# A change to a kernel

A Trainium2 kernel in Tile. Each change is traced through the code before it is run; then its result is given, and at the end why.

## The inputs

From the reference program:

~~~python
D_MODEL = 1024
BATCH = 1
SEQ = 256
DEPTH = 1
HEAD_DIM = 64
N_Q_HEADS = 8
N_KV_HEADS = 2
Q_REP = N_Q_HEADS // N_KV_HEADS
ATTN_WIDTH = N_Q_HEADS * HEAD_DIM
KV_WIDTH = N_KV_HEADS * HEAD_DIM
WINDOW = 128
ATTN_BLOCK = 128
N_GMLP_GROUPS = 8
GMLP_WIDTH = D_MODEL - ATTN_WIDTH
GMLP_GROUP_DIM = GMLP_WIDTH // N_GMLP_GROUPS
CHUNK = 128
MIX_WIDTH = ATTN_WIDTH + GMLP_WIDTH
IN_WIDTH = ATTN_WIDTH + 2 * KV_WIDTH + 2 * GMLP_WIDTH
N_EXPERTS = 32
TOP_K = 4
D_FF = D_MODEL
SWIGLU_LIMIT = 7.0
SWIGLU_ALPHA = 1.702
MOE_BLOCK = 128
LN_EPS = 1e-5
DEEPNORM_ALPHA = (2.0 * DEPTH) ** 0.25
DEEPNORM_BETA = (8.0 * DEPTH) ** -0.25
NEG_INF = -1e30
RWKV_HEADS = 8
RWKV_WIDTH = RWKV_HEADS * HEAD_DIM
MOBA_HEADS = 8
MOBA_WIDTH = MOBA_HEADS * HEAD_DIM
DECAY_LORA = 64
AAA_LORA = 64
GATE_LORA = 160
MOBA_BLOCK = 256
MOBA_TOPK = 3
Q_CHUNK = 64
ROT_DIM = HEAD_DIM // 4
ROPE_THETA = 500000.0
D_FF_2 = 2816
CONV_WIDTH = 3
NORM_EPS = 1e-6
GN_EPS = 64e-5
N_BRANCH = 2
def setup_inputs(seed=0):
    out = dict(first_inputs(seed))
    for name, value in second_inputs(seed + 1).items():
        if name != "x":
            out[name + "_2"] = value
    return out
def setup_inputs(seed=0):
    import zlib
    import numpy as np
    out = dict(_drawn_inputs(seed))
    spreads = {}
    factors = {'b_in': 3.254,
     'sinks': 8.0,
     'ln_v_g': 5.522,
     'ln_v_b': 8.0,
     'b_spatial': 3.985,
     'b_router': 3.525,
     'b_gate': 8.0,
     'b_up': 8.0,
     'b_down': 4.965,
     'norm1_g_2': 4.241,
     'w_decay_up_2': 8.0,
     'aaa_bias_2': 4.257,
     'rwkv_k_k_2': 35.88,
     'rwkv_k_a_2': 3.127,
     'rwkv_ln_g_2': 64.0,
     'rwkv_ln_b_2': 63.68,
     'q_norm_g_2': 22.34,
     'k_norm_g_2': 79.735,
     'norm2_g_2': 14.282,
     'ffn_conv_b_2': 22.184}
    for name, (base, spread) in spreads.items():
        noise = np.random.default_rng([zlib.crc32(name.encode()), seed]).standard_normal(out[name].shape)
        drawn = base * np.exp(spread * noise) if base else spread * noise
        out[name] = jnp.asarray(drawn.astype(out[name].dtype))
    for name, factor in factors.items():
        out[name] = (out[name] * factor).astype(out[name].dtype)
    return out
~~~

## The kernel

This version passes the check below. Parts that the changes do not touch are left out, as marked.

~~~python
import math
from contextlib import ExitStack
import numpy as np
import concourse.bacc as bacc
import concourse.bass as bass
import concourse.tile as tile
from concourse import bass_utils, mybir
from concourse._compat import with_exitstack
from concourse.masks import make_identity
F32 = mybir.dt.float32
F32R = mybir.dt.float32r
BF = mybir.dt.bfloat16
# ... lines 13 to 52 left out
class Net:
# ... lines 54 to 58 left out
        self.after = {}
# ... lines 60 to 166 left out
    def front(self, fctx):
# ... lines 168 to 249 left out
        self.after = {0: after_kv, 2: after_q, 4: after_g, 7: after_wo}
# ... lines 251 to 350 left out
            S.activation(st[:, 2], st[:, 2], AF.Exp)
        def normalise(i):
            t, cs = groups[i]
            n, nk = len(cs), 128 * (t + 1)
            sb, st = P[i], ST[i]
            V.tensor_tensor(st[:, 3], st[:, 3], st[:, 2], op=OP.add)
            V.reciprocal(st[:, 3], st[:, 3])
            for s in range(2):
                (G if s else V).tensor_tensor(sb[:, s], sb[:, s], st[:, 3, s, :, None].to_broadcast([128, n, nk]),
                                              op=OP.mult)
        def trp(i):
            t, cs = groups[i]
            n = len(cs)
            for s in range(2):
                pt = bank("s", [128, n, t + 1, 128])
                for j in range(n):
                    for b in range(t + 1):
                        self.tr(pt[:, j, b, :], P[i][:, s, j, b * 128:(b + 1) * 128])
                (S.copy if s else V.tensor_copy)(P[i][:, s], pt.rearrange("p j b q -> p j (b q)"))
        def pv(i, dst):
            t, cs = groups[i]
            n = len(cs)
            po = bank("mm", [128, n, 128])
            for j, c in enumerate(cs):
                for b in range(t + 1):
                    for s in range(2):
                        self.mm(po[64 * s:64 * s + 64, j, :], v[:, b, 64 * (c // 2):64 * (c // 2) + 64],
                                P[i][:, s, j, b * 128:(b + 1) * 128], start=b == 0, stop=b == t)
            evict_parts([x[:, cs[0]:cs[-1] + 1, t * 128:(t + 1) * 128] for x in dst], po)
        gx = carve(2, 1024, (NT, 512))
        uT = carve(3, 1024, (4, T))
        def gate_half(pg, i):
            w = self.parts("g")
            for kk in range(2):
                k = 2 * i + kk
                for t in range(NT):
                    self.product(pg[t], [x[:, k, t * 128:(t + 1) * 128] for x in xp], [x[:, kk, :] for x in w],
                                 k == 0, k == KC - 1)
            freed()
        def u_chunk(c):
            S.activation(uT[:, c, :], channels("u"), AF.Gelu_apprx_tanh, bias=bqs[:, 6 + c:7 + c])
        for i in range(3):
            scores(i)
        r = self.h
        for t in range(NT):
            for n in range(2):
                ns = slice(n * 512, (n + 1) * 512)
                V.scalar_tensor_tensor(r[:, t, ns], self.x[:, t, ns], ALPHA, L["bout"][:, ns], op0=OP.mult, op1=OP.add)
        p = bank("s", [128, 4, 128])
        for gg in range(8):
            self.mm(p[64 * (gg % 2):64 * (gg % 2) + 64, gg // 2, :], self.ones[:, 0:64], wT[:, gg, :])
        for c in range(4):
            V.scalar_tensor_tensor(L["bsb"][:, c], p[:, c], bqs[:, 30 + c:31 + c], L["bsb"][:, c], op0=OP.mult, op1=OP.add)
        pg = [bank("mm", [128, 512]) for _ in range(NT)]
        gate_half(pg, 0)
        normalise(0)
        gate_half(pg, 1)
        normalise(1)
        normalise(2)
        gate_half(pg, 2)
        gate_half(pg, 3)
        trp(0)
        for t in range(NT):
            V.tensor_tensor(gx[:, t], pg[t], L["bg"], op=OP.add)
            S.activation(gx[:, t], gx[:, t], AF.Gelu_apprx_tanh)
        g = gx.rearrange("p t (g d) -> p (t g) d", g=8)
        st = fp.tile([128, 16, 6], F32, name="gst")
        mv = fp.tile([128, 16, 2], F32, name="gmv")
        for j in range(16):
            V.bn_stats(st[:, j, :], g[:, j, :])
        for j in range(16):
            V.bn_aggr(mv[:, j, :], st[:, j, :])
        u_chunk(0)
        trp(1)
        trp(2)
        rs = self.rsqrt(fp, mv[:, :, 1], 16, add=1e-5)
        nb = fp.tile([128, 8], F32, name="gnb")
        V.scalar_tensor_tensor(nb, mv[:, 8:16, 0], -1.0, rs[:, 8:16], op0=OP.mult, op1=OP.mult)
        gt = g[:, 0:8]
        V.tensor_tensor(gt, gt, mv[:, 0:8, 0:1].to_broadcast([128, 8, 64]), op=OP.subtract)
# ... lines 431 to 439 stand in the diff
        through("c1")
        for c0 in (0, 2):
            p = bank("s", [128, 2, NT, 128])
            for c in range(2):
                for t in range(NT):
                    for s in range(2):
                        gg = 2 * (c0 + c) + s
                        self.mm(p[64 * s:64 * s + 64, c, t, :], gx[:, t, 64 * gg:64 * gg + 64], wT[:, gg, :])
            d = carve(0, 256 * c0, (2, NT, 128))
            uv = uT[:, c0:c0 + 2, :]
            for c in range(2):
                V.scalar_tensor_tensor(d[:, c], p[:, c], bqs[:, 26 + c0 + c:27 + c0 + c],
                                       L["bsb"][:, c0 + c, None, :].to_broadcast([128, NT, 128]), op0=OP.mult, op1=OP.add)
            V.tensor_tensor(uv, uv, d.rearrange("p c t s -> p c (t s)"), op=OP.mult)
            evict_parts([x[:, 4 + c0:6 + c0, :] for x in xp], uv)
        through("c0", "c2", "c3", "c4")
        wr = L["wr"]
        wrg = fp.tile([128, KC, NE], F32, name="wrg")
        V.tensor_tensor(wrg, wr, bqs[:, 18:26, None].to_broadcast([128, KC, NE]), op=OP.mult)
        lst = [f2.tile([128, 4, 6], F32, tag="lst", name=self.nm("lst")) for _ in range(NT)]
        pe, le, pl = {}, {}, {}
        def by_experts(key, w, rhs, n, ks=range(KC)):
            if key not in pe:
                pe[key] = bank("s", [128, n])
            for k in ks:
                j = k % 4
                self.mm(pe[key][32 * j:32 * j + 32, :], w[:, k, :], rhs(k), start=k < 4, stop=k >= 4)
            return pe[key]
        cb = fp.tile([128, 2, NE], F32, name="cb")
        hT = fp.tile([128, KC, T], F32, name="hT")
        def evict(t, n, p, q=0, w=512):
            rr = r[:, t, n * 512 + q:n * 512 + q + w]
            V.tensor_tensor(rr, rr, p, op=OP.add)
            for x in range(0, w, 256):
                V.bn_stats(lst[t][:, 2 * n + (q + x) // 256, :], rr[:, x:x + 256])
        def turned(t, c0, n):
            p = bank("s", [128, n, 128])
            for c in range(n):
                self.tr(p[:, c, :], r[:, t, (c0 + c) * 128:(c0 + c + 1) * 128])
            S.copy(hT[:, c0:c0 + n, t * 128:(t + 1) * 128], p)
        def routed(t, c0, n):
            by_experts(t, wrg, lambda k: hT[:, k, t * 128:(t + 1) * 128], 128, range(c0, c0 + n))
            if c0 + n == KC:
                le[t] = f2.tile([128, 128], F32, tag="le", name=self.nm("le"))
                S.copy(le[t], pe[t])
        def logits(t):
            pl[t] = bank("s", [128, NE])
            self.mm(pl[t], le[t], ist)
        def norm(t):
            mv = f2.tile([128, 2], F32, tag="lmv", name=self.nm("lmv"))
            nm = f2.tile([128, 2], F32, tag="lnm", name=self.nm("lnm"))
            V.bn_aggr(mv, lst[t])
            V.tensor_scalar(nm[:, 0:1], mv[:, 0:1], -1.0, None, op0=OP.mult)
            return self.rsqrt(f2, mv[:, 1:2], 1, add=1e-5), nm
        def router(t):
            p, (rs, nm) = pl[t], fac[t]
            q = f2.tile([128, NE], F32, tag="lq", name=self.nm("lq"))
            V.scalar_tensor_tensor(q, cb[:, 1], nm[:, 0:1], p, op0=OP.mult, op1=OP.add)
            V.scalar_tensor_tensor(self.lg[:, t, :], q, rs, cb[:, 0], op0=OP.mult, op1=OP.add)
            V.max(self.top[:, t, :], self.lg[:, t, :])
            V.tensor_tensor(nm[:, 1:2], nm[:, 0:1], rs, op=OP.mult)
        def spread(t):
            rs, nm = fac[t]
            S.activation(self.by_chunks(self.x[:, t, :]), self.by_rows(r[:, t, :]), AF.Identity, scale=rs, bias=nm[:, 1:2])
        def out_half(p, ts, i, w, cs=slice(0, 512)):
            for kk in range(2):
                k = 2 * i + kk
                for t in ts:
                    self.product(p[t], [x[:, k, t * 128:(t + 1) * 128] for x in xp],
                                 [x[:, kk, cs] for x in w], k == 0, k == KC - 1)
        bf, bp = L["bf"], fp.tile([128, 3, 512], BF, name="bp")
        po = [bank("mm", [128, 512]) for _ in range(NT)]
        for i in range(4):
            out_half(po, range(NT), i, self.parts("wo0"))
            freed()
            if i < 3:
                S.copy(bp[:, i], bf)
                if i < 2:
                    V.tensor_tensor(bf, bf, bp[:, i], op=OP.subtract)
            if i == 1:
# ... lines 520 to 1117 left out
    def stream(self):
# ... lines 1119 to 1128 left out
        for key, c0, n in (("lora", 1536, 288), ("k", 512, 512), ("r", 0, 512), ("v", 1024, 512),
                           ("mq", 1824, 512), ("mk", 2336, 512), ("mv", 2848, 512),
# ... lines 1131 to 1211 left out
    def mixer2(self, tctx):
# ... lines 1213 to 1220 left out
            return ps.tile(shape, F32, tag=tag, bufs=BUFS[tag], name=self.nm(tag))
        def pjb(shape):
            return bank("pj", shape)
        omu = mp.tile([128, 15], F32, name="omu")
        mu = self.vcol("rwkv_mu_2", 0, 15)
        G.tensor_scalar(omu, mu, -1.0, 1.0, op0=OP.mult, op1=OP.add)
        oka = mp.tile([128, 4], F32, name="oka")
        G.tensor_scalar(oka, self.vcol("rwkv_k_a_2", 0, 4), -1.0, 1.0, op0=OP.mult, op1=OP.add)
        brk = mp.tile([128, 4, 2], F32, name="brk")
        for p in range(4):
            G.tensor_scalar(brk[:, p, :], self.bones, self.vcol("rwkv_r_k_2", p), None, op0=OP.mult)
        selp = mp.tile([8, 8, 64], F32, tag="X", name="selp")
        G.tensor_copy(selp, self.ident[0:8, 0:8, None].to_broadcast([8, 8, 64]))
        def big(tag, shape=(4, T)):
            return mp.tile([128, *shape], F32, tag=tag, name=self.nm(tag))
        self.warm(bank("s", [128, 128]), self.acc[:, 0, 0:128], WARM[0])
        hpt = [mp.tile([128, KC, T], F32R, tag=f"hT{i}", name=f"h2p{i}") for i in range(2)]
        self.transposed_parts(self.h, hpt, lambda i: bank("pj" if i < 2 else "y", [128, 4, 128]),
                              ((0, 0), (1, 0), (0, 4), (1, 4)))
        z, zl = big("z", (12, T)), big("zl")
        def rproj(nme, j0, chunks, tags, mid={}):
            pb = [bank(tag, [128, T]) for tag in tags]
            for hf in range(4):
                w = self.parts(nme)
                for i, (c0, m) in enumerate(chunks):
                    for kk_ in range(2):
                        k = 2 * hf + kk_
                        self.product(pb[i][:m], [x[:, kk_, c0:c0 + m] for x in w], [x[:, k, :] for x in hpt],
                                     k == 0, k == KC - 1)
                self.freed()
                if hf in mid:
                    mid[hf]()
            for i, (_, m) in enumerate(chunks):
                j = j0 + i
                d = z[:, j] if j < 12 else zl[:, j - 12]
                src = pb[i]
                S.activation(d[:m], src[:m], AF.Copy, scale=omu[:m, j:j + 1])
                V.scalar_tensor_tensor(d[:m, 1:], src[:m, 0:T - 1], mu[:m, j:j + 1], d[:m, 1:],
                                       op0=OP.mult, op1=OP.add)
        four = [(128 * i, 128) for i in range(4)]
        rproj("lora", 12, [(0, 128), (128, 128), (256, 32)], ("s",) * 3)
        S.activation(zl[0:64, 0, :], zl[0:64, 0, :], AF.Tanh)
        sx = mp.tile([128, 2, T], F32, name="sx")
        e1, cs, inc, av, tmp = (big(n) for n in ("e1", "cs", "inc", "av", "tmp"))
        kk, rt = big("kk"), big("rt")
        r, k, v = z[:, 0:4, :], z[:, 4:8, :], z[:, 8:12, :]
        def lora_up(p0):
            pd, pa = bank("s", [128, 2, T]), bank("s", [128, 2, T])
            for i in range(2):
                c = slice((p0 + i) * 128, (p0 + i + 1) * 128)
                self.mm(pd[:, i, :], self.wda[0:64, c], zl[0:64, 0, :])
                self.mm(pa[:, i, :], self.wda[64:128, c], zl[64:128, 0, :])
            for i in range(2):
                S.activation(e1[:, p0 + i, :], pd[:, i, :], AF.Sigmoid, bias=self.vcol("decay_bias_2", p0 + i))
            for i in range(2):
                S.activation(av[:, p0 + i, :], pa[:, i, :], AF.Sigmoid, bias=self.vcol("aaa_bias_2", p0 + i))
            for i in range(2):
                p = p0 + i
                V.tensor_tensor_scan(cs[:, p, :], self.resets, e1[:, p, :], 0.0, op0=OP.mult, op1=OP.add)
        pjy = ("pj", "pj", "y", "y")
        rproj("k", 4, four, pjy, {1: lambda: lora_up(0), 2: lambda: lora_up(2)})
        for p in range(4):
            V.tensor_scalar(kk[:, p, :], k[:, p, :], self.vcol("rwkv_k_k_2", p), None, op0=OP.mult)
        S.activation(tmp, kk, AF.Square)
        S.activation(sx[:, 0, :], zl[:, 1, :], AF.Sigmoid)
        S.activation(sx[0:32, 1, :], zl[0:32, 2, :], AF.Sigmoid)
        V.tensor_tensor(e1, cs, e1, op=OP.subtract)
        rproj("r", 0, four, ("s",) * 4)
        rn, nrm = [], mp.tile([128, 16], F32, name="nrm")
        nT = mp.tile([8, T], F32, name="nT")
        def norms():
            pn = bank("s", [128, NT, 8])
            for t in range(NT):
                for p in range(4):
                    self.mm(pn[:, t, 2 * p:2 * p + 2], tmp[:, p, t * 128:(t + 1) * 128], self.bones)
            V.tensor_copy(nrm, pn.rearrange("p t h -> p (t h)"))
            rn.append(self.rsqrt(mp, nrm, 16, floor=1e-24))
            S.activation(e1, e1, AF.Exp, scale=-KAPPA)
        def norms_turned():
            pn = bank("s", [8, NT, 128])
# ... lines 1301 to 1314 stand in the diff
                self.mm(p[:, i, :], selp[:, 2 * (p0 + i):2 * (p0 + i) + 2, :], nT)
            V.tensor_tensor(kk[:, p0:p0 + 2, :], kk[:, p0:p0 + 2, :], p, op=OP.mult)
        V.scalar_tensor_tensor(av, kk, -1.0, av, op0=OP.mult, op1=OP.mult)
        V.tensor_tensor(k, k, tmp, op=OP.mult)
        V.tensor_tensor(kk, kk, e1, op=OP.mult)
        V.tensor_tensor(av, av, cs, op=OP.mult)
        kt = big("zl")
        V.tensor_tensor(kt, k, cs, op=OP.mult)
        G.tensor_tensor(tmp, r, k, op=OP.mult)
        dend = mp.tile([128, 4, 4], F32, name="dend")
        V.tensor_copy(dend, inc.rearrange("p c (n s) -> p c n s", s=64)[:, :, :, 63])
        dv = dend.rearrange("p c n -> p (c n)")[:, :, None].to_broadcast([128, 16, 64])
        bh, kh = cs, e1
        def ends(E, dst, src):
            E.tensor_tensor(dst.rearrange("p c (n s) -> p (c n) s", s=64), src.rearrange("p c (n s) -> p (c n) s", s=64),
                            dv, op=OP.mult)
        ends(G, kh, kt)
        QK = self.h.rearrange("p t (q h d) -> p t q h d", q=2, d=64)
        MV = mp.tile([128, NT, 512], F32, name="MV")
        qkT = mp.tile([128, 2, 4, T], F32, tag="qkT", name="qkT")
        attT = self.h[:, 0, :].rearrange("p (c t) -> p c t", c=4)
        msq = mp.tile([128, 2, NT * 8], F32, name="msq")
        def tproj(nme, evict, lhs=hpt, nh=4, tag="pj"):
            pb = []
            def step(hf):
                if hf == 0:
                    pb.extend(bank(tag, [128, 512]) for _ in range(NT))
                w = self.parts(nme)
                for t in range(NT):
                    for kk_ in range(2):
                        k = 2 * hf + kk_
                        self.product(pb[t], [x[:, k, t * 128:(t + 1) * 128] for x in lhs], [x[:, kk_, :] for x in w],
                                     k == 0, k == 2 * nh - 1)
                if hf == nh - 1:
                    for t in range(NT):
                        evict(t, pb[t])
                self.freed()
            return [lambda hf=hf: step(hf) for hf in range(nh)]
        def qk_evict(q):
            def f(t, p):
                S.copy(QK[:, t, q], p.rearrange("p (h d) -> p h d", h=8))
                sq = m2.tile([128, 512], F32, tag="PT", name=self.nm("sq"))
                S.activation(sq, p, AF.Square)
                V.tensor_reduce(msq[:, q, 8 * t:8 * t + 8], sq.rearrange("p (h d) -> p h d", h=8), op=OP.add, axis=AX.X)
            return f
        for f in tproj("mq", qk_evict(0)):
            f()
        Mab = big("Mab", (16, 128))
        for t in range(NT):
            ts = slice(t * 128, (t + 1) * 128)
            bb = [bank("s", [128, 4, 128]) for _ in range(2)]
            for p in range(4):
                for s in range(2):
                    rr = slice(64 * s, 64 * s + 64)
                    self.mm(bb[s][:, p, :], av[rr, p, ts], kk[rr, p, ts])
            for s in range(2):
                V.tensor_tensor(Mab[:, 8 * t + s:8 * t + 8:2, :], bb[s],
                                self.mask3[:, 0:1, :].to_broadcast([128, 4, 128]), op=OP.mult)
        sc0 = dr.tile([128, 16, 16], F32, name="sc0")
        sc1 = dr.tile([128, 2, 16, 16], F32, name="sc1")
        sub = big("TA", (1024,))
        LB = sub[:, 0:256].rearrange("p (a b) -> p a b", a=16)
        XB = sub[:, 256:768].rearrange("p (q a b) -> p q a b", q=2, a=16)
        lt = sub[:, 768:768 + 225]
        G.memset(XB[:, 0], 0.0)
        G.memset(XB[:, 0].rearrange("p i c -> p (i c)")[:, 0:256:17], 1.0)
        for j in range(8):
            b = slice(16 * j, 16 * j + 16)
            nc.sync.dma_start(sc0.rearrange("(u b) j t -> b j u t", b=8)[j], Mab[b, :, b])
        nc.sync.dma_start(LB, sc0)
        AW = mp.tile([128, NT, 8, 2, 64], F32, tag="AW", name="AW")
        BK = mp.tile([128, NT, 2, 512], F32, name="BK")
        VT = mp.tile([128, NT, 512], F32, name="VT")
        def tokens(t, q, src):
            p = bank("s", [128, 4, 128])
            for c in range(4):
                self.tr(p[:, c, :], src[:, c, t * 128:(t + 1) * 128])
            if q == 0:
                S.copy(VT[:, t, :], p.rearrange("p c s -> p (c s)"))
            elif q == 1:
# ... lines 1395 to 1400 stand in the diff
        def gram(t):
            ts = slice(t * 128, (t + 1) * 128)
            for p in range(4):
                bb = [bank("s", [128, 3, 128]) for _ in range(2)]
                for q, (l, m) in enumerate(((kt, kk), (av, rt), (kt, rt))):
                    for s in range(2):
                        rr = slice(64 * s, 64 * s + 64)
                        self.mm(bb[s][:, q], l[rr, p, ts], m[rr, p, ts])
                for s in range(2):
                    V.tensor_tensor(M3[t][:, 2 * p + s], bb[s], self.mask3, op=OP.mult)
        ends(V, bh, av)
        gram(0)
        def substitution():
            for i in range(1, 16):
                w = lt[:, :i * i].rearrange("p (c j) -> p c j", j=i)
                V.tensor_tensor(w, XB[:, 0, 0:i, 0:i].rearrange("p j c -> p c j"),
                                LB[:, 0:i, i].rearrange("p (o j) -> p o j", o=1).to_broadcast([128, i, i]), op=OP.mult)
                yield
                V.tensor_reduce(XB[:, 0, i, 0:i], w, op=OP.add, axis=AX.X)
                yield
            V.tensor_copy(XB[:, 1].rearrange("p c i -> p i c"), XB[:, 0])
            nc.sync.dma_start(sc1, XB)
        def qk_norm(q):
            rs = []
            yield from self.rsqrt_steps(mp, msq[:, q], 16, mul=1.0 / 64, add=1e-6, out=rs)
            rs = rs[0].rearrange("p (t h) -> p t h", t=NT)
            for t in (1, 0):
                E = G if q < t else V
                E.tensor_tensor(QK[:, t, q], QK[:, t, q], rs[:, t, :, None].to_broadcast([128, 8, 64]), op=OP.mult)
                E.tensor_tensor(QK[:, t, q], QK[:, t, q], self.qkg[:, q:q + 1, :].to_broadcast([128, 8, 64]),
                                op=OP.mult)
                yield
            cos = self.cos[:, :, None, :].to_broadcast([128, NT, 8, 8])
            sin = self.sin[:, :, None, :].to_broadcast([128, NT, 8, 8])
            x1, x2 = QK[:, :, q, :, 0:8], QK[:, :, q, :, 8:16]
            rr = [m2.tile([128, NT, 8, 8], F32, tag="rr", bufs=4, name=self.nm("rr")) for _ in range(4)]
            for o, xx, cc in zip(rr, (x1, x2, x2, x1), (cos, sin, cos, sin)):
                V.tensor_tensor(o, xx, cc, op=OP.mult)
# ... lines 1439 to 1446 stand in the diff
        for t in range(NT):
            for q, src in enumerate((kk, bh, kh)):
                tokens(t, q + 1, src)
        pb = bank("s", [128, NT, 8])
        for t in range(NT):
            for p in range(4):
                self.mm(pb[:, t, 2 * p:2 * p + 2], tmp[:, p, t * 128:(t + 1) * 128], brk[:, p, :])
        bonus = mp.tile([128, NT, 8], F32, name="bonus")
        S.copy(bonus, pb)
        def load_x(t):
            X, XT = big("X", (8, 128)), big("XT", (8, 128))
            G.memset(X, 0.0)
            G.memset(XT, 0.0)
            for j in range(8):
                b = slice(16 * j, 16 * j + 16)
                v1 = sc1.rearrange("(t u b) q i c -> t b q i u c", t=NT, b=8)[t, j]
                nc.sync.dma_start(X[b, :, b], v1[0])
                nc.sync.dma_start(XT[b, :, b], v1[1])
            return X, XT
        def qk_tr(q):
            for t in range(NT):
                p = bank("s", [128, 4, 128])
                src = QK[:, t, q].rearrange("p h d -> p (h d)")
                for c in range(4):
                    self.tr(p[:, c, :], src[:, c * 128:(c + 1) * 128])
                S.copy(qkT[:, q, :, t * 128:(t + 1) * 128], p)
        groups = [(0, (0, 1, 2, 3)), (1, (0, 1)), (1, (2, 3))]
        PP = {}
        def scores(i):
            t, cs_ = groups[i]
            n, nk = len(cs_), 128 * (t + 1)
            pp = [bank("s", [128, n, nk]) for s in range(2)]
            sb2 = big(("e1", "cs")[i % 2], (2, n, nk))
            for j, c in enumerate(cs_):
                for s in range(2):
                    rr = slice(64 * s, 64 * s + 64)
                    self.mm(pp[s][:, j, :], qkT[rr, 0, c, t * 128:(t + 1) * 128], qkT[rr, 1, c, 0:nk])
            for s in range(2):
                sb = sb2[:, s]
                msk = (self.m1 if t else self.m0)
                V.scalar_tensor_tensor(sb, pp[s], 0.125, msk[:, None, :].to_broadcast([128, n, nk]),
                                       op0=OP.mult, op1=OP.add)
                st = m2.tile([128, 2, 4], F32, tag="ast", bufs=3, name=self.nm("ast"))
                mx, sm = (st[:, q, :n] for q in range(2))
                V.tensor_reduce(mx, sb, op=OP.max, axis=AX.X, negate=True)
                for j in range(n):
                    S.activation(sb[:, j, :], sb[:, j, :], AF.Exp, bias=mx[:, j:j + 1], accum_out=sm[:, j:j + 1])
                V.reciprocal(sm, sm)
                G.tensor_tensor(sb, sb, sm[:, :, None].to_broadcast([128, n, nk]), op=OP.mult)
                PP[i, s] = sb
        def pv(i):
            t, cs_ = groups[i]
            n = len(cs_)
            PT = []
            for s in range(2):
                pt = bank("s", [128, n, t + 1, 128])
                for j in range(n):
                    for b in range(t + 1):
                        self.tr(pt[:, j, b, :], PP[i, s][:, j, b * 128:(b + 1) * 128])
                PT.append(m2.tile([128, n, t + 1, 128], F32, tag="PT", name=self.nm("PT")))
                if s:
                    S.copy(PT[s], pt)
                else:
                    V.tensor_copy(PT[s], pt)
            po = bank("s", [128, n, 128])
            for j, c in enumerate(cs_):
                for b in range(t + 1):
                    for s in range(2):
                        self.mm(po[64 * s:64 * s + 64, j, :], MV[:, b, 128 * c + 64 * s:128 * c + 64 * s + 64],
                                PT[s][:, j, b, :], start=b == 0, stop=b == t)
            V.tensor_copy(attT[:, cs_[0]:cs_[-1] + 1, t * 128:(t + 1) * 128], po)
        gates = {}
        def gate(n):
            def f(t, p):
                if n not in gates:
                    gates[n] = big(("av", "kk", "zl", "tmp")[n], (NT, 512))
                S.activation(gates[n][:, t], p, AF.Sigmoid)
            return tproj(f"g{n}", f)
        tail = {}
        def tail_weights():
            tail["wgu"] = wgu = big("e1", (2, 512))
            nc.sync.dma_start(wgu[:, 0, :], a["w_gate_up_2"][0, 0:128, :])
            nc.sync.dma_start(wgu[0:32, 1, :], a["w_gate_up_2"][0, 128:160, :])
            tail["lngb"] = lngb = big("cs", (2, 512))
            nc.sync.dma_start(lngb[:, 0, :], bcast_rows(a["rwkv_ln_g_2"], 512))
            nc.sync.dma_start(lngb[:, 1, :], bcast_rows(a["rwkv_ln_b_2"], 512))
        def heads(ap):
            return ap.rearrange("p (h d) -> p h d", h=8)
        def normalised(t):
            y = yo[:, t]
            st = m2.tile([128, 8, 6], F32, tag="yst", name=self.nm("yst"))
            mv = m2.tile([128, 8, 2], F32, tag="ymv", name=self.nm("ymv"))
            for j in range(8):
                V.bn_stats(st[:, j, :], y[:, j, :])
            for j in range(8):
                V.bn_aggr(mv[:, j, :], st[:, j, :])
            V.tensor_tensor(y, y, mv[:, :, 0:1].to_broadcast([128, 8, 64]), op=OP.subtract)
            rs = self.rsqrt(m2, mv[:, :, 1], 8, add=64e-5)
            V.tensor_tensor(y, y, rs[:, :, None].to_broadcast([128, 8, 64]), op=OP.mult)
        def group_norm(t):
            wgu, lngb = tail["wgu"], tail["lngb"]
            y = yo[:, t]
            vb = m2.tile([128, 512], F32, tag="PT", name=self.nm("vb"))
            G.tensor_tensor(heads(vb), heads(VT[:, t, :]), bonus[:, t, :, None].to_broadcast([128, 8, 64]), op=OP.mult)
            G.tensor_tensor(vb, vb, lngb[:, 1, :], op=OP.add)
            p = bank("s", [128, 512])
            ts = slice(t * 128, (t + 1) * 128)
            self.mm(p, sx[:, 0, ts], wgu[:, 0, :], stop=False)
            self.mm(p, sx[0:32, 1, ts], wgu[0:32, 1, :], start=False)
            V.tensor_tensor(y, y, heads(lngb[:, 0, :]), op=OP.mult)
            V.tensor_tensor(y, y, heads(vb), op=OP.add)
            V.tensor_tensor(heads(VT[:, t, :]), y, heads(p), op=OP.mult)
        attp = []
        def att_parts():
            p = mp.tile([128, 2, 4, T], F32R, tag="qkT", name="attp")
            S.copy(p[:, 0], attT)
            V.tensor_tensor(p[:, 1], attT, p[:, 0].bitcast(F32), op=OP.subtract)
            attp.extend(p[:, i] for i in range(2))
        def branch_b(n):
            def f(t, p):
                gb = gates[2 + n][:, t]
                V.tensor_tensor(gb, gb, p, op=OP.mult)
            return tproj(f"bb{n}", f, attp, 2, ("y", "pj")[n])
        mvs = tproj("mv", lambda t, p: S.copy(MV[:, t, :], p))
        g3 = gate(3)
        fill = [lambda: scores(0), g3[0], lambda: scores(1), g3[1], lambda: pv(0), lambda: pv(1), lambda: scores(2), g3[2], lambda: pv(2), g3[3], att_parts, tail_weights]
        for n in (2, 0, 1):
            fill += gate(n)
        def filler(n=1):
            for _ in range(n):
                if fill:
                    fill.pop(0)()
        ST = {}
        yo = AW[:, :, :, 0, :]
        for t in range(NT):
            ts = slice(t * 128, (t + 1) * 128)
            M = M3[t]
            X, XT = load_x(t)
            if t == 0:
# ... lines 1586 to 1593 stand in the diff
            p = bank("y", [128, 8, 64])
            for h in range(8):
                self.mm(p[:, h, :], M[:, h, 0, :], VT[:, t, 64 * h:64 * h + 64])
            S.copy(AW[:, t, :, 1, :], p)
            Z = big("inc", (8, 128))
            for lvl, msk in enumerate((self.off16, self.off32)):
                for h0 in (0, 4):
                    p = bank("s", [128, 4, 128])
                    for h in range(4):
                        self.mm(p[:, h, :], Mab[:, 8 * t + h0 + h, :], X[:, h0 + h, :])
                    V.tensor_tensor(Z[:, h0:h0 + 4, :], p, msk[:, None, :].to_broadcast([128, 4, 128]), op=OP.mult)
                filler()
                for h0 in (0, 4):
                    hs = slice(h0, h0 + 4)
                    if lvl == 0:
                        p = bank("s", [128, 4, 128])
                        for h in range(h0, h0 + 4):
                            self.mm(p[:, h - h0, :], XT[:, h, :], Z[:, h, :])
                    p2 = bank("s", [128, 4, 128])
                    for h in range(h0, h0 + 4):
                        self.mm(p2[:, h - h0, :], Z[:, h, :], XT[:, h, :])
                    if lvl == 0:
                        V.tensor_tensor(X[:, hs, :], X[:, hs, :], p, op=OP.add)
                    V.tensor_tensor(XT[:, hs, :], XT[:, hs, :], p2, op=OP.add)
                filler()
            self.dump(f"XT{t}", XT)
            TA = big("TA", (8, 2, 64))
            for h0 in (0, 4):
                p = bank("s", [128, 4, 128])
                for h in range(4):
                    self.mm(p[:, h, :], XT[:, h0 + h, :], AW[:, t, h0 + h].rearrange("p a d -> p (a d)"))
                S.copy(TA[:, h0:h0 + 4].rearrange("p h a d -> p h (a d)"), p)
            filler()
            QT = mp.tile([128, 4, 128], F32, tag="QT", name=self.nm("QT"))
            p = bank("s", [128, 4, 128])
            for h in range(8):
                s = h % 2
                self.mm(p[64 * s:64 * s + 64, h // 2, :], TA[:, h, 0, :], M[:, h, 1, :])
            V.tensor_tensor(QT, p, rt[:, :, ts], op=OP.add)
            NM = {}
            for c in range(2):
                ch = 2 * t + c
                if ch == 3:
                    continue
                rr = slice(64 * c, 64 * c + 64)
                p = bank("s", [128, 2, 4, 64])
                for h in range(8):
                    s, hp = h % 2, h // 2
                    hc = slice(64 * h, 64 * h + 64)
                    self.mm(p[64 * s:64 * s + 64, 0, hp, :], BK[rr, t, 0, hc], TA[rr, h, 1, :], stop=False)
                    self.mm(p[64 * s:64 * s + 64, 0, hp, :], BK[rr, t, 1, hc], VT[rr, t, hc], start=False)
                    if ch:
                        self.mm(p[64 * s:64 * s + 64, 1, hp, :], TA[rr, h, 0, :], BK[rr, t, 0, hc])
                nm = mp.tile([128, 2, 4, 64], F32, tag=f"NM{c}", name=self.nm("NM"))
                S.copy(nm[:, 0], p[:, 0])
                if ch:
                    G.tensor_tensor(nm[:, 1], self.id64[:, None, :].to_broadcast([128, 4, 64]),
                                    dend[:, :, ch:ch + 1].to_broadcast([128, 4, 64]), op=OP.mult)
                    V.tensor_tensor(nm[:, 1], nm[:, 1], p[:, 1], op=OP.add)
                NM[c] = nm
            yb = [bank("y", [128, 4, 64]) for _ in range(2)]
            for h in range(8):
                s, hp = h % 2, h // 2
                self.mm(yb[s][:, hp, :], M[:, h, 1, :], TA[:, h, 1, :], stop=False)
                self.mm(yb[s][:, hp, :], M[:, h, 2, :], VT[:, t, 64 * h:64 * h + 64], start=False, stop=True)
            yt = yo[:, t].rearrange("p (a s) d -> p a s d", s=2)
            S.copy(yt[:, :, 0, :], yb[0])
            S.copy(yt[:, :, 1, :], yb[1])
            for c in range(2):
                ch = 2 * t + c
                if ch < 3:
                    if ch == 0:
                        ST[1] = NM[0][:, 0]
                        continue
                    st = mp.tile([128, 4, 64], F32, tag="ST", bufs=2, name=self.nm("ST"))
                    p = bank("s", [128, 4, 64])
                    for h in range(8):
                        s, hp = h % 2, h // 2
                        hr = slice(64 * s, 64 * s + 64)
                        self.mm(p[hr, hp, :], NM[c][hr, 1, hp, :], ST[ch][hr, hp, :])
# ... lines 1674 to 1706 left out
        def branch_a(n):
# ... lines 1708 to 1711 left out
            return tproj(f"ba{n}", f, [yT[:, i] for i in range(2)], 2, ("y", "pj")[n])
# ... lines 1713 to 1720 left out
        ba, wo = [branch_a(n) for n in range(2)], tproj("wo0", out_evict(0), bT, tag="y")
# ... lines 1722 to 1822 left out
~~~

## The check

Each version is built for the chip and then run in the instruction-level simulator with its race detector on. The run must end, and the outputs must be finite and agree with the reference within bounds. A version can fail by a data race, a semaphore race, a deadlock, NaN or inf, wrong values, a read of memory that it has not written, or a refusal by the build. The simulator fills memory that was never written with NaN and refuses most reads of bytes that still belong to an earlier tile. Tile gives a tile its slot at its first write; tiles of one tag take their slots in the order in which the code first writes them, while other ready work may be reordered; a deadlock over slots is found when the kernel is built.

## Change 1, to the kernel above

~~~diff
--- before.py
+++ after.py
@@ -431,9 +431,9 @@
         V.tensor_tensor(gt, gt, rs[:, 0:8, None].to_broadcast([128, 8, 64]), op=OP.mult)
         u_chunk(1)
         u_chunk(2)
-        u_chunk(3)
         for j in range(8):
             S.activation(g[:, 8 + j, :], g[:, 8 + j, :], AF.Identity, scale=rs[:, 8 + j:9 + j], bias=nb[:, j:j + 1])
+        u_chunk(3)
         xp = part_tiles()
         for i in range(3):
             pv(i, xp)
@@ -1301,14 +1301,14 @@
             for t in range(NT):
                 self.tr(pn[:, t, :], rn[0][:, 8 * t:8 * t + 8])
             V.tensor_copy(nT, pn)
+        def factors():
             S.activation(inc, cs, AF.Exp, scale=-KAPPA)
             S.activation(cs, cs, AF.Exp, scale=KAPPA)
-        def factors():
             for p in range(4):
                 S.activation(tmp[:, p, :], av[:, p, :], AF.Identity, scale=self.vcol("rwkv_k_a_2", p),
                              bias=oka[:, p:p + 1])
             G.tensor_tensor(rt, r, inc, op=OP.mult)
-        rproj("v", 8, four, pjy, {0: norms, 1: norms_turned, 2: factors})
+        rproj("v", 8, four, pjy, {0: norms, 1: factors, 2: norms_turned})
         for p0 in (0, 2):
             p = bank("s", [128, 2, T])
             for i in range(2):
@@ -1395,6 +1395,8 @@
                 S.copy(AW[:, t, :, 0, :], p.rearrange("p c (s d) -> p (c s) d", s=2))
             else:
                 S.copy(BK[:, t, q - 2, :], p.rearrange("p c s -> p (c s)"))
+        mks = tproj("mk", qk_evict(1))
+        mks[0]()
         for t in range(NT):
             tokens(t, 0, v)
         M3 = {0: big("z", (8, 3, 128))}
@@ -1439,8 +1441,6 @@
                 yield
             V.tensor_tensor(x1, rr[0], rr[1], op=OP.subtract)
             V.tensor_tensor(x2, rr[2], rr[3], op=OP.add)
-        mks = tproj("mk", qk_evict(1))
-        mks[0]()
         self.alternate(substitution(), qk_norm(0))
         for f in mks[1:]:
             f()
@@ -1586,8 +1586,8 @@
                 self.alternate(qk_norm(1))
                 for f in mvs[:4]:
                     f()
+                qk_tr(0)
                 qk_tr(1)
-                qk_tr(0)
             filler(2)
             if t == 1:
                 normalised(0)
~~~

### Trace

1. The diff, hunk by hunk.
   - Hunk 1: `u_chunk(3)` moves below the eight ACT affines on `g[:, 8 + j, :]`. Touches `gx` (carve 2), `uT[:, 3]` (carve 3), `rs`, `nb`.
   - Hunk 2: the two `Exp` lines move from `norms_turned` to the head of `factors`; the hooks become 0 norms, 1 factors, 2 norms_turned. Touches `inc`, `cs`, `tmp`, `rt`, `nT`, one "s" bank.
   - Hunks 3 and 4: `mks = tproj(...)` and `mks[0]()` move ahead of `tokens(t, 0, v)`. Touches "pj", the weight stream and `hpt`.
   - Hunk 5: `qk_tr(0)` now precedes `qk_tr(1)`. Touches "s" banks and `qkT`.

2. Hunk 1. Does `u_chunk(3)` share bytes with the affines? It writes `uT[:, 3, :]`, from `carve(3, 1024, (4, T))`. The affines read and write slices 8 to 15 of `gx`, from `carve(2, 1024, (NT, 512))`. Their operands are `rs[:, 8 + j:9 + j]`, j=0 giving column 8, j=3 column 11, j=7 column 15 of 16, and `nb[:, j:j+1]`, columns 0 to 7 of 8. Both tiles are written by the preceding `self.rsqrt` and `scalar_tensor_tensor`. The two groups are disjoint.

3. Can the ACT order form a cycle? The affines wait on VectorE results traced earlier, and no printed operand there depends on u chunk 3. `uT[:, 3]` is first read in the `for c0 in (0, 2)` loop at c0=2, still after its write. The consumption order of "u" remains chunks 0, 1, 2, 3, before `through("c1")`. The bodies of `channels`, `carve` and the `after` hooks are left out.

4. Hunk 2, data. Are `inc` and `cs` formed from the right values? The scan in `lora_up` fills `cs` during "k"; then `e1 = cs - e1` reads raw `cs` before "r". At hook 0, `norms` exponentiates `e1`, not `cs`. At hook 1, `inc = exp(-KAPPA*cs)` comes before `cs = exp(KAPPA*cs)`. Each runs once, so no double exponent arises. `rt = r * inc` follows and reads the new `inc`; `r = z[:, 0:4]` was finished by the "r" projection.

5. Is `tmp` overwritten before its squares are consumed? `norms` at hook 0 issues eight matmuls (t=0..1, p=0..3) reading `tmp`. `factors` at hook 1 writes `tmp[:, p, :]`. The reads are traced first, so Tile orders ACT's write behind PE's reads. `av` was written in both `lora_up` calls.

6. Does `norms_turned` at hook 2 find its input? `rn.append(...)` ran at hook 0, and `rn[0][:, 0:8]` and `[:, 8:16]` cover the 16 columns. No `rsqrt` is called between hooks 0 and 2, so no later tile claims that slot. `nT` is read only in the `for p0 in (0, 2)` loop after the whole projection. `factors` takes no bank, so the "s" sequence is still pn, pn; the projection holds only `pjy`.

7. Hunks 3 and 4. Is every name ready? `tproj`, `qk_evict` and `hpt` are defined above. Step 0 extends `pb` with two "pj" banks, multiplies k=0 and 1 for t=0 and 1, and calls `freed()`; with hf=0 and nh=4 no eviction happens. It starts each group at k==0 and the last comes at k==7 in `mks[3]`.

8. Does anything between the new and old place contend for "pj" or the stream? `tokens(t, 0, v)` and `gram(0)` take "s" banks; `ends` takes none. The printed allocation order within "pj" stays mq pair, mk pair, mv pair, and the stream order stays mq, mk. The mq pair is released by `QK` copies and squares, none of which waits for mk. Holding the mk pair longer blocks no printed user. `big("z")` for `M3[0]` waits for the reads of `v`, which the mk step does not touch.

9. DMA order: the `sc0` stores and `LB` load are traced before `mks[0]`, and `sc1` after, as earlier. Any prefetch from `freed()` waits on readers of weight slots, and those readers do not need `sc1` or the substitution.

10. Hunk 5. `qk_norm(0)` ended before `mks[1:]`, and `qk_norm(1)` immediately before. Each `qk_tr(q)` reads its own `QK[:, t, q]` and writes `qkT[:, q]`, four transposes into one 2 KiB bank for t=0 and 1. `attT` aliases `self.h[:, 0]`, but `pv` first runs in `filler`, after both. `scores` needs both halves, also from `filler`. The order between them carries no value.

11. Weighing. Every move keeps writers before readers, and each tag's printed first-write order survives, except that the "s" banks of `qk_tr(0)` now come before those of `qk_tr(1)`. The riskiest new access is the earlier overwrite of `tmp` and `cs`; `{0: norms, 1: factors, 2: norms_turned}` closes it, with `norms` still first. What remains is the unseen body of `channels` and its hooks. The forecast is a pass.

Verdict before the run: it passes the check (chance of passing: 92 in 100).

### Result

The version passed the check. It also gave the right result on a Trainium2 chip.

## Why change 1 passed

A near version read memory that it had not written, or went out of bounds:

~~~text
RuntimeError: Attempt to read data for sbuf tensor inc_850_5370 (id: 561) accessed memory that's potentially conflicting with
  - w_797_4990 (line 163, id: 522)
~~~

From that version to this one:

~~~diff
--- before.py
+++ after.py
@@ -1302,7 +1302,7 @@
                 self.tr(pn[:, t, :], rn[0][:, 8 * t:8 * t + 8])
             V.tensor_copy(nT, pn)
+        def factors():
             S.activation(inc, cs, AF.Exp, scale=-KAPPA)
             S.activation(cs, cs, AF.Exp, scale=KAPPA)
-        def factors():
             for p in range(4):
                 S.activation(tmp[:, p, :], av[:, p, :], AF.Identity, scale=self.vcol("rwkv_k_a_2", p),
~~~

The easiest break was the read of `inc` in `factors`. That function now runs at hook 1, while `norms_turned` runs at hook 2. `G.tensor_tensor(rt, r, inc, op=OP.mult)` therefore needs `inc` written at hook 1 or earlier. The line that keeps it right is `S.activation(inc, cs, AF.Exp, scale=-KAPPA)`, now at the head of `factors`. It precedes `S.activation(cs, cs, AF.Exp, scale=KAPPA)`, so `inc` still comes from raw `cs`.

The near version differs only in where `def factors():` stands. There both Exp lines belong to `norms_turned`, and the swapped hooks run `factors` first. The product then reads `inc` before any write. The message names a read of `inc_850_5370` that conflicts with `w_797_4990`, an earlier tile whose bytes likely lay there. The message does not name the reading instruction; the multiply into `rt` is the first printed read. That a tile owns its slot only from its first write comes from the check's rules; the refusal comes from the message.

`tmp` is overwritten one hook earlier than before, but `norms` at hook 0 traces its matmul reads first. The early `mks[0]()` needs only `hpt`, streamed weights and the "pj" pair.

The trace in hindsight. The forecast was right. Step 4 decided it: it found that `inc` is written at hook 1 and that `rt` reads it afterwards. Step 11 is false in "the earlier overwrite of `tmp` and `cs`": only `tmp` moves, from hook 2 to hook 1, while `cs` is overwritten at hook 1 before and after the change. Step 11 also credits the hook map and `norms` first; the near version keeps both and fails, so the line that closes the risk to `inc` is its Exp inside `factors`. Step 10 is false in that `qk_norm(1)` ended immediately before the `qk_tr` calls: `for f in mvs[:4]` runs between them, which does not disturb the order of `QK` writes and reads. Step 3 left the bodies of `channels`, `carve` and the `after` hooks open, and step 9 argued about an unprinted prefetch; the pass settles both for this version.

To carry over. When callbacks run from a hook map are reordered and a write is moved between their bodies, list for each tile the hook of its first write and of its first read. Here `inc` depended on which function held the Exp lines as well as on the order of the map.
